# A change to a kernel

A Trainium2 kernel in raw Bass. Each change is traced through the code before it is run; then its result is given, and at the end why.

## The inputs

From the reference program:

~~~python
D_MODEL = 1024
BATCH = 1
SEQ = 128
DEPTH = 2
DEC_BATCH = 1
DEC_SEQ = 128
PAST_LEN = 128
GRID_W = 64
N_EVEN = (DEPTH + 1) // 2
N_ODD = DEPTH // 2
N_HEADS_A = D_MODEL // 256
HEAD_DIM_A = 64
VAL_DIM_A = 2 * HEAD_DIM_A
MIX_A = N_HEADS_A * VAL_DIM_A
QK_W = N_HEADS_A * 2 * HEAD_DIM_A
SG_GROUPS = 4
SG_CHUNK = 128
SG_DIM = (D_MODEL - MIX_A) // SG_GROUPS
MIX_B = SG_GROUPS * SG_DIM
IN_W = 2 * QK_W + MIX_A + 2 * MIX_B
POOL_WINDOWS = (2, 4, 8, 16)
POOL_DIM = D_MODEL // len(POOL_WINDOWS)
N_EXPERTS = 16
N_EXPERT_GROUPS = 4
EXPERTS_PER_GROUP = N_EXPERTS // N_EXPERT_GROUPS
TOP_K = 2
D_FF_EXPERT = D_MODEL // 2
ROPE_BASE = 10000.0
Q_BLOCK = 128
N_MOD = 6
EPS = 1e-6
kernel_name = 'hybrid_diffusion_prefix_trunk_step'
~~~

The reference program's inputs, by name, type and shape:

~~~text
x_prompt: float32 [1, 128, 1024]
x_sample: float32 [1, 128, 1024]
cache_k: float32 [1, 1, 128, 4, 2, 64]
cache_v: float32 [1, 1, 128, 4, 128]
c: float32 [1, 1024]
c_ctx: float32 [1024]
norm1_g: float32 [2, 1024]
norm2_g: float32 [2, 1024]
w_ada: float32 [2, 1024, 6144]
b_ada: float32 [2, 6144]
w_in: float32 [1, 1024, 2560]
w_out: float32 [1, 1024, 1024]
q_norm_g: float32 [1, 64]
k_norm_g: float32 [1, 64]
lam_q1: float32 [1, 64]
lam_k1: float32 [1, 64]
lam_q2: float32 [1, 64]
lam_k2: float32 [1, 64]
subln_g: float32 [1, 128]
sg_w: float32 [1, 4, 128, 128]
sg_b: float32 [1, 4, 128]
pool_w: float32 [1, 4, 256, 256]
pool_scale: float32 [1, 1024]
router_w: float32 [1024, 16]
router_b: float32 [16]
w_gate: float32 [2, 16, 1024, 512]
w_up: float32 [2, 16, 1024, 512]
w_down: float32 [2, 16, 512, 1024]
~~~

## The kernel

This version passes the check below. Parts that the changes do not touch are left out, as marked.

~~~python
from contextlib import ExitStack
import math
import numpy as np
import concourse.bass as bass
from concourse import mybir
F32 = mybir.dt.float32
I32 = mybir.dt.int32
BF16 = mybir.dt.bfloat16
ALU = mybir.AluOpType
ACT = mybir.ActivationFunctionType
AX_X = mybir.AxisListType.X
P = 128
D = 1024
KD = D // P
NS = 2
H, DH = 4, 64
NE = 16
FF = 512
KF = FF // P
CAP = 64
NTILE = NS * P // CAP
SLOT = 4096
NSLOT = 9
LAM0 = 0.8 - 0.6 * math.exp(0.0)
EPS = 1e-6
NPART = 3
BIG = 1.0e30
GRID_W = 64
WINDOWS = (2, 4, 8, 16)
SH1, SC1, G1, SH2, SC2, G2 = range(6)
C_ID, C_UP, C_ONE, C_POOL = 0, 128, 256, 384
C_SEL = C_POOL + 4 * P
C_CMP = C_SEL + 2 * P
C_IOTA = C_CMP + NE
C_RANK = C_IOTA + NTILE * CAP
C_COS = C_RANK + 20
C_SIN = C_COS + 64
C_PART = C_SIN + 64
C_N = C_PART + NPART - 1
# ... lines 40 to 66 left out
NPAIR = NE // 2
PAIR_UNITS = 6
def ring_plan():
    filled, last = [0] * NSLOT, [None] * NSLOT
# ... lines 71 to 78 left out
        for kind, u, slot in plan:
# ... lines 80 to 83 left out
        last = [None] * NSLOT
# ... lines 85 to 87 left out
def trunk_kernel(nc, x_prompt, x_sample, cache_k, cache_v, c, c_ctx, norm1_g, norm2_g, w_ada, b_ada,
# ... lines 89 to 92 left out
    with ExitStack() as ctx:
        def sb(name, shape, dt=F32):
            return ctx.enter_context(nc.sbuf_tensor(name, shape, dt))
        def sem(name):
            return ctx.enter_context(nc.semaphore(name))
        ring = sb("ring", [P, NSLOT * SLOT])
        x = sb("x", [P, NS, D])
        h = sb("h", [P, NS, D])
        hT = sb("hT", [P, KD, NS * P])
        modp = sb("modp", [P, 3, 512], BF16)
        sel_b = sb("sel_b", [P, NS * P], BF16)
        tab = sb("tab", [P, C_N])
        gam = sb("gam", [P, D])
        bada = sb("bada", [32, 512])
        condT = sb("condT", [P, KD, 32])
        cond = sb("cond", [P, NS, KD])
        rwp = sb("rwp", [P, KD, 32])
        zero_b = sb("zero_b", [P, 512], BF16)
        rb = sb("rb", [P, NE])
        work = sb("work", [P, 3840])
        st = sb("st", [P, 9 * 8])
        rt = sb("rt", [P, 11 * 32 + 48])
        posm = sb("posm", [P, NS, NE + 2])
        gt = sb("gt", [P, NS, NE + 2])
        cnt = sb("cnt", [1, NPAIR], I32)
        vecs = sb("vecs", [P, 2 * 64 + P + 4 + 4])
        bank = [ctx.enter_context(nc.psum_tensor(f"bank{i}", [P, 512], F32)) for i in range(8)]
        def col(a, n):
            return tab[:, a:a + n]
        ident, upper, ones = col(C_ID, P), col(C_UP, P), col(C_ONE, P)
        def slot(i, n=SLOT):
            return ring[:, i * SLOT:i * SLOT + n]
        at = [4 * SLOT]
        def take(n):
            at[0] += n
            assert at[0] <= 7 * SLOT
            return ring[:, at[0] - n:at[0]]
        qk = take(2048).rearrange("p (s t n) -> p s t n", s=NS, t=2)
        vv = take(1024).rearrange("p (s n) -> p s n", s=NS)
# ... lines 132 to 144 left out
        tmp = work[:, 2048:2560]
        xs = work[:, 0:1024]
        xg = work[:, 1024:2048].rearrange("p (k s) -> p k s", k=KD)
        act = work[:, 2048:2560]
        actT = work[:, 2560:3072].rearrange("p (k s) -> p k s", k=KF)
        ysb = work[:, 2048:3072].rearrange("p (q n) -> p q n", q=2)
        STg = work[:, 3072:3328].rearrange("p (s t) -> p s t", s=NS)
        S = work[:, 3328:3584].rearrange("p (s c) -> p s c", s=NS)
        Sg = work[:, 3584:3840].rearrange("p (s c) -> p s c", s=NS)
        gate = work[:, 1024:2048].rearrange("p (q n) -> p q n", q=2)
        rest = work[:, 2048:2560]
        lgT = work[:, 3072:3328]
        rw = work[:, 3072:3200].rearrange("p (k e) -> p k e", k=KD)
        pscale = work[:, 0:1024]
        sq_junk = work[:, 2560:3584]
        hTf = hT[:, :, :].rearrange("p k t -> p (k t)")
        o_xg = hTf[:, 0:1024].rearrange("p (k s) -> p k s", k=KD)
        o_S = hTf[:, 1024:1280].rearrange("p (s c) -> p s c", s=NS)
        o_Sg = hTf[:, 1280:1536].rearrange("p (s c) -> p s c", s=NS)
        lams = work[:, 2560:2816]
        qg, kg, subg = vecs[:, 0:64], vecs[:, 64:128], vecs[:, 128:256]
        lamv, sgbT = vecs[:, 256:260], vecs[:, 260:264]
        ssq = st[:, 0:8]
        qss = st[:, 8:16]
        oss = st[:, 16:24]
        mx = st[:, 24:40].rearrange("p (s c h) -> p s c h", s=NS, c=2)
        esum = st[:, 40:56].rearrange("p (s c h) -> p s c h", s=NS, c=2)
        w_landed = [sem(f"w_landed{i}") for i in range(NSLOT)]
        first_in, attn_in, gam_in, ps_in = sem("first_in"), sem("attn_in"), sem("gam_in"), sem("ps_in")
# ... lines 174 to 188 left out
        res_ready, gate_sb, res_used, x_ready = sem("res_ready"), sem("gate_sb"), sem("res_used"), sem("x_ready")
        lgT_psum, lgT_sb = sem("lgT_psum"), sem("lgT_sb")
        logit_psum, router_exp, chosen, pos_psum, routed = (sem("logit_psum"), sem("router_exp"),
                                                            sem("chosen"), sem("pos_psum"), sem("routed"))
# ... lines 193 to 199 left out
        ovf_pe, ovf_act, ovf_dve = sem("ovf_pe"), sem("ovf_act"), sem("ovf_dve")
# ... lines 201 to 203 left out
        def expert_weights(w, l, e, n):
            flat = w.rearrange("l e (p k) f -> (l e) p (k f)", k=n)
            return flat[bass.ds(NE * l + e, 1), :, :].rearrange("a p n -> p (a n)")
# ... lines 207 to 211 left out
        def _(eng):
            def wait_used(name):
                kind, u = name
                if kind == "ada":
                    eng.wait_ge(ada_done, u // 4 + 1)
                elif kind == "win":
                    eng.wait_ge(win_psum, 2 * u + 2)
                elif kind == "wout":
                    eng.wait_ge(res_ready, u + 3)
                else:
                    eng.wait_ge(pool_done, 1)
            def unit(name):
# ... lines 224 to 227 left out
                if kind == "pool":
                    dst = slot(i, 2048).rearrange("p (m n) -> p m n", m=8)
                    eng.dma_start(dst, pool_v).then_inc(w_landed[i], 16)
                    return
                src = {"ada": lambda: ada_v[u // 12, :, :, 512 * (u % 12):512 * (u % 12) + 512],
                       "win": lambda: win_v[:, :, 512 * u:512 * u + 512],
                       "wout": lambda: wout_v[:, :, 512 * u:512 * u + 512]}[kind]()
                eng.dma_start(slot(i).rearrange("p (k n) -> p k n", k=KD), src).then_inc(w_landed[i], 16)
            def wait_expert_unit(l, n, it):
                done = (gate_done, up_done, down_done)[n % PAIR_UNITS // 2]
                eng.wait_ge(done, 3 * it + (NPAIR * l + n // PAIR_UNITS + 1))
            def load_pair(l, p, it):
                start, _, last_unit = LAYER[l]
                for j in range(PAIR_UNITS):
                    n = PAIR_UNITS * p + j
                    i = (start + n) % NSLOT
                    if n >= NSLOT:
                        wait_expert_unit(l, n - NSLOT, it)
                    elif last_unit[i]:
                        wait_used(last_unit[i])
# ... lines 248 to 251 left out
                    w, k = ((w_gate, KD), (w_up, KD), (w_down, KF))[j // 2]
                    eng.dma_start(slot(i), expert_weights(w, l, 6 * it + (2 * p + j % 2), k)).then_inc(w_landed[i], 16)
            for dst, src in ((cond[:, 0, :], c_ctx.rearrange("(p k) -> p k", k=KD)),
                             (cond[:, 1, :], c[0].rearrange("(p k) -> p k", k=KD)),
                             (bada[0:24, :], b_ada.rearrange("l (u n) -> (l u) n", n=512)),
                             (bada[24:32, :], b_ada[0].rearrange("(u n) -> u n", n=512)[0:8, :])):
                eng.dma_start(dst, src).then_inc(first_in, 16)
            eng.dma_start(tab[:, :], table[:, :]).then_inc(tab_in, 16)
            for name in first_units:
# ... lines 261 to 264 left out
            for l in range(2):
                load_pair(l, 0, 0)
                load_pair(l, 1, 0)
                with eng.Fori(0, 2) as it:
                    for p in range(2, 5):
                        load_pair(l, p, it)
                if l == 0:
                    for n, name in enumerate(second_units):
                        if n < NSLOT:
                            wait_expert_unit(0, NPAIR * PAIR_UNITS - NSLOT + n, 0)
                        unit(name)
            for s, y in enumerate((y_prompt, y_sample)):
                eng.wait_ge(x_ready, 7 + s)
                eng.dma_start(y[0], x[:, s, :]).then_inc(y_out, 16)
            eng.wait_ge(y_out, 32)
        @block.gpsimd
        def _(eng):
            eng.wait_ge(qk_ready, 3)
            eng.dma_start(state_k[0, 0].rearrange("t h c d -> t (h c d)"), qk[:, 0, 1, :]).then_inc(state_out, 16)
            eng.wait_ge(win_evac, 5)
            eng.dma_start(state_v[0, 0].rearrange("t h d -> t (h d)"), vv[:, 0, :]).then_inc(state_out, 16)
            eng.wait_ge(state_out, 32)
        def mod_unit(j, hf):
            return 2 * j + hf
        @block.tensor
        def _(eng):
            mm = nc.tensor.matmul
            def ada_batch(b, chunks=range(KD)):
                if b >= 2:
                    eng.wait_ge(mod_ready, b - 1)
                ws = []
                for g in range(4):
                    i, fill, _ = UNIT["ada", 4 * b + g]
                    eng.wait_ge(w_landed[i], 16 * fill)
                    ws.append(slot(i).rearrange("p (k n) -> p k n", k=KD))
                out = bank[6 + b % 2]
                for k in chunks:
                    for g in range(4):
                        mm(out[32 * g:32 * g + 32, :], condT[:, k, :], ws[g][:, k, :],
                           start=k == 0, stop=False, skip_group_check=True)
                if KD - 1 not in chunks:
                    return
                for g in range(4):
                    a = 4 * b + g
                    last = mm(out[32 * g:32 * g + 2 * NPART, :],
                              ident[0:32, a:a + 1].broadcast_to([32, 2 * NPART]), bada[:, :],
                              start=False, stop=True, skip_group_check=True)
                last.then_inc(ada_done, 1)
            def broadcast_mod(out, l, j, hf, s):
                u = mod_unit(j, hf)
                g = u % 4
                eng.wait_ge(mod_ready, 3 * l + u // 4 + 1)
                return mm(out, sel_b[32 * g:32 * g + 32, s * P:(s + 1) * P],
                          modp[32 * g:32 * g + 32, u // 4 % 3, :], start=True, stop=True)
            def norm_scales(n):
                for cc in range(4):
                    if cc >= 2:
                        eng.wait_ge(sc_used, 4 * n + cc - 1)
                    broadcast_mod(bank[6 + cc % 2][:, :], n // 2, 3 * (n % 2) + 1, cc % 2,
                                  cc // 2).then_inc(sc_ready, 1)
            def norm_shifts(n):
                for cc in range(4):
                    broadcast_mod(bank[cc][:, :], n // 2, 3 * (n % 2), cc % 2, cc // 2).then_inc(sh_ready, 1)
            def transpose_rows(cidx, wait_source):
                for ii in range(4 * cidx, 4 * cidx + 4):
                    s, j = (ii % 4) // 2, ii % 2
                    wait_source(s)
                    if ii >= 2:
                        eng.wait_ge(tr_done, ii - 1)
                    for kk in range(4):
                        last = nc.tensor.transpose(bank[4 + j][:, kk * P:(kk + 1) * P],
                                                   h[:, s, 4 * j + kk::KD], ident)
                    last.then_inc(tr_psum, 1)
            def residual_gates(r, l, j):
                for ri in range(4 * r, 4 * r + 4):
                    if ri % 4 >= 2:
                        eng.wait_ge(gate_sb, ri - 1)
                    broadcast_mod(bank[4 + ri % 2][:, :], l, j, ri % 2, (ri % 4) // 2).then_inc(res_ready, 1)
            def route(l):
# ... lines 344 to 364 left out
                mm(bank[6][:, 96:112], ones, m0, start=True, stop=False)
                mm(bank[6][:, 96:112], ones, m1, start=False, stop=True).then_inc(pos_psum, 1)
            def gather(src, q):
                for s in range(NS):
                    last = mm(bank[6 + q][:, :], src[:, s, :], h[:, s, 512 * q:512 * q + 512],
                              start=s == 0, stop=s == NS - 1)
                return last
            def gathered_transposes():
                for k in range(KD):
                    last = nc.tensor.transpose(bank[4 + k // 4][:, (k % 4) * P:(k % 4 + 1) * P], xs[:, k::KD], ident)
                return last
            def side_by_side(out, lhs, wa, wb, nk):
                for k in range(nk):
                    for q, w in enumerate((wa, wb)):
                        last = mm(out[CAP * q:CAP * (q + 1), :], lhs[:, k, CAP * q:CAP * (q + 1)], w(k),
                                  start=k == 0, stop=k == nk - 1, skip_group_check=True)
                return last
            def project(out, lhs, slots):
                v = [slot(i).rearrange("p (k f) -> p k f", k=KD) for i in slots]
                return side_by_side(out, lhs, lambda k: v[0][:, k, :], lambda k: v[1][:, k, :], KD)
            def down(slots, q):
                v = [slot(i).rearrange("p (k d) -> p k d", k=KF) for i in slots]
                cs = slice(512 * q, 512 * q + 512)
                return side_by_side(bank[6 + q], actT, lambda k: v[0][:, k, cs], lambda k: v[1][:, k, cs], KF)
            def activation_transposes():
                for k in range(KF):
                    last = nc.tensor.transpose(bank[4][:, k * P:(k + 1) * P], act[:, k::KF], ident)
                return last
            def scatter_transposes(sg):
                for s in range(NS):
                    last = nc.tensor.transpose(bank[5][:, s * P:(s + 1) * P], sg[:, s, :], ident)
                return last
            def scatter():
                for s in range(NS):
                    for q in range(2):
                        last = mm(bank[2 * s + q][:, :], STg[:, s, :], ysb[:, q, :], start=False, stop=False,
                                  skip_group_check=True)
                return last
            def pair(l, p, it=None):
                start, filled, _ = LAYER[l]
                ln = NPAIR * l
                t = 0 if it is None else 3 * it
                first = it is None and p == 0
                slots, landed = [], []
                for j in range(PAIR_UNITS):
                    n = PAIR_UNITS * p + j
                    i = (start + n) % NSLOT
                    slots.append(i)
                    fills = filled[i] + 1 + sum((start + m) % NSLOT == i for m in range(n))
                    landed.append(16 * fills if it is None else 32 * it + 16 * fills)
                def wait_unit(*js):
                    for j in js:
                        eng.wait_ge(w_landed[slots[j]], landed[j])
                def tile(q):
                    base = 18 * (ln + p) + 6 * q + (0 if it is None else 54 * it)
                    eng.wait_ge(ovf_dve, base + 1)
                    gather(o_S, 0)
                    gather(o_S, 1).then_inc(ovf_pe, 1)
                    eng.wait_ge(ovf_dve, base + 2)
                    gathered_transposes().then_inc(ovf_pe, 1)
                    eng.wait_ge(ovf_dve, base + 3)
                    project(bank[4], o_xg, slots[0:2])
                    project(bank[5], o_xg, slots[2:4]).then_inc(ovf_pe, 1)
                    eng.wait_ge(ovf_dve, base + 4)
                    activation_transposes()
                    scatter_transposes(o_Sg).then_inc(ovf_pe, 1)
                    eng.wait_ge(ovf_dve, base + 5)
                    down(slots[4:6], 0)
                    down(slots[4:6], 1).then_inc(ovf_pe, 1)
                    eng.wait_ge(ovf_dve, base + 6)
                    scatter().then_inc(ovf_pe, 1)
                n = eng.value_load(cnt[0:1, bass.ds(t + p, 1)], min_val=0, max_val=NS * P)
                eng.wait_ge(xg_act, t + (9 * l + p + 1))
                eng.wait_ge(xg_dve, t + (9 * l + p + 1))
                with eng.If(n > CAP):
                    wait_unit(*range(PAIR_UNITS))
                    tile(0)
                    with eng.If(n > 2 * CAP):
                        tile(1)
                        tile(2)
                    with eng.Else():
                        eng.wait_ge(ovf_pe, 18 * (ln + p) + 6 + (0 if it is None else 54 * it))
                        eng.sem_inc(ovf_pe, 12)
                    eng.nop()
                with eng.Else():
                    eng.sem_inc(ovf_pe, 18)
                wait_unit(0, 1)
                project(bank[4], xg, slots[0:2]).then_inc(gate_done, 1)
                wait_unit(2, 3)
                project(bank[5], xg, slots[2:4]).then_inc(up_done, 1)
                eng.wait_ge(S_ready, t + (9 * l + p + 2))
                gather(S, 0).then_inc(gat_done, 1)
                eng.wait_ge(Sg_ready, t + (ln + p + 1))
                eng.wait_ge(act_ready, t + (ln + p + 1))
                activation_transposes().then_inc(actT_psum, 1)
                scatter_transposes(Sg).then_inc(actT_psum, 1)
                gather(S, 1).then_inc(gat_done, 1)
                wait_unit(4, 5)
                eng.wait_ge(actT_ready, t + (ln + p + 1))
                eng.wait_ge(xs_ready, 2 * t + (2 * (9 * l + p + 2) - 1))
                down(slots[4:6], 0).then_inc(down_half, 1)
                eng.wait_ge(xs_ready, 2 * t + 2 * (9 * l + p + 2))
                down(slots[4:6], 1).then_inc(down_done, 1)
                eng.wait_ge(ST_ready, t + (ln + p + 1))
                gathered_transposes().then_inc(xgT_psum, 1)
                eng.wait_ge(y_act, t + (ln + p + 1))
                eng.wait_ge(y_dve, t + (ln + p + 1))
                scatter().then_inc(scat_done, 1)
            def moe(l):
                eng.wait_ge(routed, l + 1)
                eng.wait_ge(S_ready, 9 * l + 1)
                gather(S, 0).then_inc(gat_done, 1)
                gather(S, 1).then_inc(gat_done, 1)
                eng.wait_ge(xs_ready, 2 * (9 * l + 1))
                gathered_transposes().then_inc(xgT_psum, 1)
                pair(l, 0)
                pair(l, 1)
# ... lines 482 to 525 left out
            def score(b, s, cmap, heads):
                keys, n = (kTp, P) if s == 0 else (kTs, 2 * P)
                r = slice(64 * cmap, 64 * cmap + 64)
                for q, hh in enumerate(heads):
                    last = mm(bank[b][:, q * n:(q + 1) * n], qT[r, s, hh, :], keys[r, hh, :], start=True, stop=True)
                return last
# ... lines 532 to 619 left out
        def _(eng):
            eng.dma_start(gam[:, :], norm1_g[0:1, :].broadcast_to([P, D])).then_inc(gam_in, 16)
            for dst, src in ((ck, cache_k[0, 0].rearrange("t h c d -> t (h c d)")),
                             (cv, cache_v[0, 0].rearrange("t h d -> t (h d)")),
# ... lines 624 to 633 left out
                             (rw[:, :, :], router_w.rearrange("(p k) e -> p k e", k=KD))):
                eng.dma_start(dst, src).then_inc(attn_in, 16)
            def evac(dst, b, cols=slice(0, 512)):
                return eng.activation(dst, b[:, cols], ACT.Copy)
            def evac_mod(b):
                eng.wait_ge(ada_done, b + 1)
                evac(modp[:, b % 3, :], bank[6 + b % 2]).then_inc(mod_first, 1)
            def squares(n):
                for s in range(NS):
                    if n:
                        eng.wait_ge(x_ready, 2 * (n - 1) + s + 1)
                    eng.activation(hTf[:, s * D:(s + 1) * D], x[:, s, :], ACT.Square,
                                   accum_out=ssq[:, 2 * n + s:2 * n + s + 1]).then_inc(ss_ready, 1)
            def evac_gates(r):
                for ri in range(4 * r, 4 * r + 4):
                    eng.wait_ge(res_ready, ri + 1)
                    if ri % 4 >= 2:
                        eng.wait_ge(res_used, ri - 1)
                    evac(gate[:, ri % 2, :], bank[4 + ri % 2]).then_inc(gate_sb, 1)
            def evac_transposes(cidx):
                for ii in range(4 * cidx, 4 * cidx + 4):
                    s, j = (ii % 4) // 2, ii % 2
                    eng.wait_ge(tr_psum, ii + 1)
                    eng.activation(hT[:, 4 * j:4 * j + 4, s * P:(s + 1) * P],
                                   bank[4 + j][:, :].rearrange("p (k t) -> p k t", k=4),
                                   ACT.Copy).then_inc(tr_done, 1)
            def pair(l, p, it=None):
                ln = NPAIR * l
                t = 0 if it is None else 3 * it
                n = eng.value_load(cnt[0:1, bass.ds(t + p, 1)], min_val=0, max_val=NS * P)
                def tile(q):
                    eng.wait_ge(ovf_pe, 18 * (ln + p) + 6 * q + 3 + (0 if it is None else 54 * it))
                    eng.activation(act, bank[4][:, :], ACT.Silu).then_inc(ovf_act, 1)
                with eng.If(n > CAP):
                    tile(0)
                    with eng.If(n > 2 * CAP):
                        tile(1)
                        tile(2)
                    with eng.Else():
                        eng.wait_ge(ovf_act, 3 * (ln + p) + 1 + (0 if it is None else 9 * it))
                        eng.sem_inc(ovf_act, 2)
                    eng.nop()
                with eng.Else():
                    eng.sem_inc(ovf_act, 3)
                eng.wait_ge(gate_done, t + (ln + p + 1))
                eng.activation(act, bank[4][:, :], ACT.Silu).then_inc(silu_done, 1)
                for q in range(2):
                    eng.wait_ge(gat_done, 2 * t + (2 * (9 * l + p + 1) + q + 1))
                    evac(xs[:, 512 * q:512 * q + 512], bank[6 + q]).then_inc(xs_ready, 1)
                eng.wait_ge(down_half, t + (ln + p + 1))
                evac(ysb[:, 0, :], bank[6]).then_inc(y_act, 1)
                eng.wait_ge(xgT_psum, t + (9 * l + p + 2))
                evac(work[:, 1024:1536], bank[4]).then_inc(xg_act, 1)
            def moe(l):
                eng.wait_ge(logit_psum, l + 1)
                eng.activation(rt[:, 0:32], bank[6][:, 0:32], ACT.Exp, scale=-1.0).then_inc(router_exp, 1)
                for q in range(2):
                    eng.wait_ge(gat_done, 2 * 9 * l + q + 1)
                    evac(xs[:, 512 * q:512 * q + 512], bank[6 + q]).then_inc(xs_ready, 1)
                eng.wait_ge(xgT_psum, 9 * l + 1)
                evac(work[:, 1024:1536], bank[4]).then_inc(xg_act, 1)
                eng.wait_ge(routed, l + 1)
                pair(l, 0)
                pair(l, 1)
                with eng.Fori(0, 2) as it:
                    for p in range(2, 5):
                        pair(l, p, it)
            def load_gamma(v, used):
                eng.wait_ge(gam_used, used)
                eng.dma_start(gam[:, :], v.broadcast_to([P, D])).then_inc(gam_in, 16)
            eng.wait_ge(first_in, 16 * 4)
            eng.wait_ge(zeroed, 1)
            for i in range(NPART):
                eng.activation(condT[:, :, NS * i:NS * (i + 1)].rearrange("p k s -> p s k"), cond[:, :, :],
                               ACT.Silu).then_inc(cond_ready, 1)
            eng.wait_ge(x_in, 32)
            squares(0)
# ... lines 711 to 713 left out
            for i in range(10):
                u, s = i // 2, i % 2
                eng.wait_ge(win_psum, i + 1)
                dst = (qk[:, s, 0, :], qk[:, s, 1, :], vv[:, s, :], gu[:, s, :], gv[:, s, :])[u]
                eng.activation(dst, bank[i % 2][:, :], ACT.Copy if u < 3 else ACT.Gelu_apprx_tanh).then_inc(win_evac, 1)
            load_gamma(norm2_g[0:1, :], 1)
            for i in (2, 3):
                eng.wait_ge(qkT_psum, i + 1)
                dst = qT[:, 1, :, :] if i == 2 else kTs[:, :, P:2 * P]
                eng.activation(dst, bank[2 + i][:, :].rearrange("p (h t) -> p h t", h=H), ACT.Copy).then_inc(qkT_act, 1)
            eng.wait_ge(lam_dots, 1)
            eng.activation(lamv[:, 2:4], lamv[:, 0:2], ACT.Exp).then_inc(lam_exp, 1)
# ... lines 726 to 734 left out
            for i, dst in enumerate((work[:, 0:512], work[:, 1024:1536], work[:, 1536:2048])):
                eng.wait_ge(aT_psum, i + 1)
                evac(dst, bank[i]).then_inc(aT_sb, 1)
            for s in range(NS):
                eng.wait_ge(o_psum, s + 1)
# ... lines 740 to 750 left out
            moe(0)
            eng.wait_ge(scat_done, NPAIR)
            eng.dma_start(pscale, pool_scale[0:1, :].broadcast_to([P, D])).then_inc(ps_in, 16)
            eng.wait_ge(xg_dve, 9)
            evac_gates(1)
            squares(2)
            evac_mod(3)
            for ii in range(4):
                s, j = ii // 2, ii % 2
                eng.wait_ge(dT_psum, ii + 1)
                eng.activation(hT[:, 4 * j:4 * j + 4, s * P:(s + 1) * P],
                               bank[4 + j][:, :].rearrange("p (k t) -> p k t", k=4), ACT.Copy).then_inc(dT_sb, 1)
            load_gamma(norm2_g[1:2, :], 3)
            evac_mod(4)
# ... lines 765 to 772 left out
        def _(eng):
            steps = [0]
            def chain(ins):
                steps[0] += 1
                ins.then_inc(dve_step, 1)
                eng.wait_ge(dve_step, steps[0])
            def rstd(v, n):
                w = v.shape[1]
                y, t = st[:, 56:56 + w], st[:, 64:64 + w]
                chain(eng.tensor_scalar(v, v, 1.0 / n, EPS, ALU.mult, ALU.add))
                chain(eng.tensor_scalar(t.bitcast(I32), v.bitcast(I32), 1, None, ALU.logical_shift_right))
                chain(eng.tensor_scalar(y.bitcast(I32), t.bitcast(I32), -1.0, float(0x5f3759df), ALU.mult, ALU.add))
                for i in range(3):
                    chain(eng.tensor_tensor(t, y, y, ALU.mult))
                    chain(eng.scalar_tensor_tensor(t, t, -0.5, v, ALU.mult, ALU.mult))
                    chain(eng.scalar_tensor_tensor(v if i == 2 else y, t, 1.5, y, ALU.add, ALU.mult))
            def split(b):
                eng.wait_ge(mod_first, b + 1)
                v, part = bank[6 + b % 2][:, :], modp[:, b % 3, :]
                chain(eng.scalar_tensor_tensor(rest, part, col(C_PART, 1), v, ALU.mult, ALU.add))
                chain(eng.tensor_copy(part, rest))
                eng.scalar_tensor_tensor(part, part, col(C_PART + 1, 1), rest, ALU.mult,
                                         ALU.add).then_inc(mod_ready, 1)
                eng.wait_ge(mod_ready, b + 1)
# ... lines 797 to 840 left out
            def r2(a, n=16):
                return rt[:, a:a + 2 * n].rearrange("p (s e) -> p s e", s=NS)
            def bcast(ap, shape):
                return ap.broadcast_to(shape)
            def first_of(out, v, m, w, rank, n):
                shape = [P, NS, n]
                chain(eng.tensor_reduce(m, v, axis=AX_X, op=ALU.max))
                chain(eng.tensor_tensor(w, v, m.unsqueeze(2).broadcast_to(shape), ALU.is_equal))
                chain(eng.tensor_tensor(w, w, rank.unsqueeze(1).broadcast_to(shape), ALU.mult))
                chain(eng.tensor_reduce(m, w, axis=AX_X, op=ALU.max))
                chain(eng.tensor_tensor(out, w, m.unsqueeze(2).broadcast_to(shape), ALU.is_equal))
            def route(l):
# ... lines 853 to 864 left out
                for s in range(NS):
# ... lines 866 to 869 left out
                    chain(eng.tensor_tensor(ps[:, :, 5:6], vs[:, :, 1:2], vs[:, :, 2:3], ALU.add))
                chain(eng.tensor_reduce(gs, pair, axis=AX_X, op=ALU.max))
                first_of(g1h, gs, m, w4, col(C_RANK + 16, 4), 4)
                chain(eng.tensor_copy(ing.rearrange("p s (g e) -> p s g e", g=4),
                                      g1h.unsqueeze(3).broadcast_to([P, NS, 4, 4])))
                chain(eng.tensor_tensor(sel, sel, ing, ALU.mult))
                chain(eng.tensor_scalar(ing, ing, 1.0, BIG, ALU.subtract, ALU.mult))
                chain(eng.tensor_tensor(sel, sel, ing, ALU.add))
                first_of(one1, sel, m, w16, col(C_RANK, 16), 16)
                chain(eng.scalar_tensor_tensor(sel, one1, -4.0 * BIG, sel, ALU.mult, ALU.add))
                first_of(one2, sel, m, w16, col(C_RANK, 16), 16)
                eng.tensor_tensor(mask, one1, one2, ALU.add).then_inc(chosen, 1)
                eng.wait_ge(chosen, l + 1)
                chain(eng.tensor_tensor(w16, mask, sc, ALU.mult))
                chain(eng.tensor_reduce(m, w16, axis=AX_X, op=ALU.add))
                chain(eng.reciprocal(m, m))
                chain(eng.tensor_tensor(gt[:, :, 0:NE], w16, m.unsqueeze(2).broadcast_to([P, NS, NE]), ALU.mult))
                eng.wait_ge(pos_psum, l + 1)
                pp = bank[6][:, 64:96].rearrange("p (s e) -> p s e", s=NS)
                chain(eng.scalar_tensor_tensor(w16, pp, 1.0, mask, ALU.add, ALU.mult))
                chain(eng.tensor_scalar(posm[:, :, 0:NE], w16, 1.0, None, ALU.subtract))
                eng.tensor_reduce(cnt[:, :], bank[6][0:1, 96:112].rearrange("p (a b) -> p a b", b=2), axis=AX_X,
                                  op=ALU.max).then_inc(routed, 1)
                eng.wait_ge(routed, l + 1)
            def one_hot(dst, e, q):
                shape = [P, NS, 2, CAP]
                return eng.tensor_tensor(dst.rearrange("p s (e c) -> p s e c", e=2),
                                         posm[:, :, bass.ds(e, 2)].unsqueeze(3).broadcast_to(shape),
                                         col(C_IOTA + q * CAP, CAP).unsqueeze(1).unsqueeze(1).broadcast_to(shape),
                                         ALU.is_equal)
            def pair(l, p, it=None):
                ln = NPAIR * l
                t = 0 if it is None else 3 * it
                e = 2 * p if it is None else 6 * it + 2 * p
                n = eng.value_load(cnt[0:1, bass.ds(t + p, 1)], min_val=0, max_val=NS * P)
                def tile(q):
                    base = 18 * (ln + p) + 6 * q + (0 if it is None else 54 * it)
                    one_hot(o_S, e, q + 1)
                    one_hot(o_Sg, e, q + 1)
                    eng.drain()
                    v = o_Sg.rearrange("p s (e c) -> p s e c", e=2)
                    eng.tensor_tensor(v, v, gt[:, :, bass.ds(e, 2)].unsqueeze(3).broadcast_to([P, NS, 2, CAP]),
                                      ALU.mult).then_inc(ovf_dve, 1)
                    eng.wait_ge(ovf_pe, base + 1)
                    eng.tensor_copy(xs[:, 0:512], bank[6][:, :])
                    eng.tensor_copy(xs[:, 512:1024], bank[7][:, :]).then_inc(ovf_dve, 1)
                    eng.wait_ge(ovf_pe, base + 2)
                    eng.tensor_copy(hTf[:, 0:512], bank[4][:, :])
                    eng.tensor_copy(hTf[:, 512:1024], bank[5][:, :]).then_inc(ovf_dve, 1)
                    eng.wait_ge(ovf_act, 3 * (ln + p) + q + 1 + (0 if it is None else 9 * it))
                    eng.tensor_tensor(act, act, bank[5][:, :], ALU.mult).then_inc(ovf_dve, 1)
                    eng.wait_ge(ovf_pe, base + 4)
                    eng.tensor_copy(work[:, 2560:3072], bank[4][:, :])
                    eng.tensor_copy(work[:, 3072:3328], bank[5][:, 0:256]).then_inc(ovf_dve, 1)
                    eng.wait_ge(ovf_pe, base + 5)
                    eng.tensor_copy(ysb[:, 0, :], bank[6][:, :])
                    eng.tensor_copy(ysb[:, 1, :], bank[7][:, :]).then_inc(ovf_dve, 1)
                with eng.If(n > CAP):
                    tile(0)
                    with eng.If(n > 2 * CAP):
                        tile(1)
                        tile(2)
                    with eng.Else():
                        eng.wait_ge(ovf_dve, 18 * (ln + p) + 6 + (0 if it is None else 54 * it))
                        eng.sem_inc(ovf_dve, 12)
                    eng.nop()
                with eng.Else():
                    eng.sem_inc(ovf_dve, 18)
                eng.wait_ge(gat_done, 2 * t + 2 * (9 * l + p + 1))
                one_hot(S, e + 2, 0).then_inc(S_ready, 1)
                one_hot(Sg, e, 0).then_inc(Sg_half, 1)
                eng.wait_ge(Sg_half, t + (ln + p + 1))
                v = Sg.rearrange("p s (e c) -> p s e c", e=2)
                eng.tensor_tensor(v, v, gt[:, :, bass.ds(e, 2)].unsqueeze(3).broadcast_to([P, NS, 2, CAP]),
                                  ALU.mult).then_inc(Sg_ready, 1)
                eng.wait_ge(silu_done, t + (ln + p + 1))
                eng.wait_ge(up_done, t + (ln + p + 1))
                eng.tensor_tensor(act, act, bank[5][:, :], ALU.mult).then_inc(act_ready, 1)
                eng.wait_ge(actT_psum, 2 * t + (2 * (ln + p) + 1))
                eng.tensor_copy(work[:, 2560:3072], bank[4][:, :]).then_inc(actT_ready, 1)
                eng.wait_ge(actT_psum, 2 * t + (2 * (ln + p) + 2))
                eng.tensor_copy(work[:, 3072:3328], bank[5][:, 0:256]).then_inc(ST_ready, 1)
                eng.wait_ge(down_done, t + (ln + p + 1))
                eng.tensor_copy(ysb[:, 1, :], bank[7][:, :]).then_inc(y_dve, 1)
                eng.wait_ge(xgT_psum, t + (9 * l + p + 2))
                eng.tensor_copy(work[:, 1536:2048], bank[5][:, :]).then_inc(xg_dve, 1)
            def moe(l):
                route(l)
                one_hot(S, 0, 0).then_inc(S_ready, 1)
                eng.wait_ge(xgT_psum, 9 * l + 1)
                eng.tensor_copy(work[:, 1536:2048], bank[5][:, :]).then_inc(xg_dve, 1)
                pair(l, 0)
                pair(l, 1)
                with eng.Fori(0, 2) as it:
                    for p in range(2, 5):
                        pair(l, p, it)
# ... lines 966 to 970 left out
            eng.wait_ge(tab_in, 16)
            eng.tensor_copy(sel_b[:, :], col(C_SEL, NS * P)).then_inc(sel_ready, 1)
            eng.wait_ge(cond_ready, NPART)
            norm(0, ())
            eng.wait_ge(attn_in, 16 * 13)
            eng.tensor_copy(rwp[:, :, 0:NE], rw[:, :, :]).then_inc(rw_ready, 1)
            chain(eng.tensor_tensor(lams[:, 0:128], lams[:, 0:128], lams[:, 128:256], ALU.mult))
            eng.tensor_reduce(lamv[:, 0:2], lams[:, 0:128].rearrange("p (a n) -> p a n", a=2), axis=AX_X,
# ... lines 979 to 1013 left out
            for i, dst in enumerate((qT[:, 0, :, :], kTp)):
                eng.wait_ge(qkT_psum, i + 1)
                eng.tensor_copy(dst, bank[2 + i][:, :].rearrange("p (h t) -> p h t", h=H)).then_inc(qkT_dve, 1)
            for g, (s, b0, heads) in enumerate(((0, 0, 4), (1, 2, 2), (1, 4, 2))):
                eng.wait_ge(score_psum, g + 1)
# ... lines 1019 to 1057 left out
_INS = ['x_prompt', 'x_sample', 'cache_k', 'cache_v', 'c', 'c_ctx', 'norm1_g', 'norm2_g', 'w_ada', 'b_ada',
        'w_in', 'w_out', 'q_norm_g', 'k_norm_g', 'lam_q1', 'lam_k1', 'lam_q2', 'lam_k2', 'subln_g',
        'sg_w', 'sg_b', 'pool_w', 'pool_scale', 'router_w', 'router_b', 'w_gate', 'w_up', 'w_down']
_OUTS = [(1, P, D), (1, P, D), (1, 1, P, H, 2, DH), (1, 1, P, H, 2 * DH)]
def kernel(**inputs):
# ... lines 1063 to 1068 left out
    for name in _INS:
# ... lines 1070 to 1072 left out
        args.append(nc.dram_tensor(f"in_{name}_dram", a.shape, _mybir.dt.from_np(a.dtype), kind="ExternalInput").ap())
    t = constant_table()
    arrays["in_table_dram"] = t
    args.append(nc.dram_tensor("in_table_dram", t.shape, _mybir.dt.float32, kind="ExternalInput").ap())
    for i, shape in enumerate(_OUTS):
        args.append(nc.dram_tensor(f"out_{i}_dram", shape, _mybir.dt.float32, kind="ExternalOutput").ap())
# ... lines 1079 to 1082 left out
~~~

## The check

Each version is built for the chip and then run in the instruction-level simulator with its race detector on. The run must end, and the outputs must be finite and agree with the reference within bounds. A version can fail by a data race, a semaphore race, a deadlock, NaN or inf, wrong values, a read of memory that it has not written, or a refusal by the build. The simulator fills memory that was never written with NaN and refuses most reads of bytes that still belong to an earlier tile.

## Change 1, to the kernel above

~~~diff
--- before.py
+++ after.py
@@ -114,7 +114,7 @@
         rt = sb("rt", [P, 11 * 32 + 48])
         posm = sb("posm", [P, NS, NE + 2])
         gt = sb("gt", [P, NS, NE + 2])
-        cnt = sb("cnt", [1, NPAIR], I32)
+        cnt = sb("cnt", [1, NE + NPAIR], I32)
         vecs = sb("vecs", [P, 2 * 64 + P + 4 + 4])
         bank = [ctx.enter_context(nc.psum_tensor(f"bank{i}", [P, 512], F32)) for i in range(8)]
         def col(a, n):
@@ -158,7 +158,8 @@
         pscale = work[:, 0:1024]
         sq_junk = work[:, 2560:3584]
         hTf = hT[:, :, :].rearrange("p k t -> p (k t)")
-        o_xg = hTf[:, 0:1024].rearrange("p (k s) -> p k s", k=KD)
+        o_xg = hTf[:, 0:512].rearrange("p (k s) -> p k s", k=4)
+        o_up = hTf[0:CAP, 512:1024]
         o_S = hTf[:, 1024:1280].rearrange("p (s c) -> p s c", s=NS)
         o_Sg = hTf[:, 1280:1536].rearrange("p (s c) -> p s c", s=NS)
         lams = work[:, 2560:2816]
@@ -284,6 +285,34 @@
             eng.wait_ge(win_evac, 5)
             eng.dma_start(state_v[0, 0].rearrange("t h d -> t (h d)"), vv[:, 0, :]).then_inc(state_out, 16)
             eng.wait_ge(state_out, 32)
+        def overflow(eng, own, per_tile, l, p, it, tile):
+            t = 0 if it is None else 3 * it
+            e0 = 2 * p if it is None else 6 * it + 2 * p
+            per_expert = 3 * per_tile
+            base = 2 * per_expert * (NPAIR * l + p)
+            def so_far(n):
+                return base + n if it is None else 6 * per_expert * it + (base + n)
+            n = eng.value_load(cnt[0:1, bass.ds(t + (NE + p), 1)], min_val=0, max_val=NS * P)
+            with eng.If(n > CAP):
+                for j in range(2):
+                    if j:
+                        eng.wait_ge(own, so_far(per_expert))
+                        eng.nop()
+                    ne = eng.value_load(cnt[0:1, bass.ds(e0 + j, 1)], min_val=0, max_val=NS * P)
+                    with eng.If(ne > CAP):
+                        tile(j, 0)
+                        with eng.If(ne > 2 * CAP):
+                            tile(j, 1)
+                            tile(j, 2)
+                        with eng.Else():
+                            eng.wait_ge(own, so_far(per_expert * j + per_tile))
+                            eng.sem_inc(own, 2 * per_tile)
+                        eng.nop()
+                    with eng.Else():
+                        eng.sem_inc(own, per_expert)
+                    eng.nop()
+            with eng.Else():
+                eng.sem_inc(own, 2 * per_expert)
         def mod_unit(j, hf):
             return 2 * j + hf
         @block.tensor
@@ -415,39 +444,50 @@
                 def wait_unit(*js):
                     for j in js:
                         eng.wait_ge(w_landed[slots[j]], landed[j])
-                def tile(q):
-                    base = 18 * (ln + p) + 6 * q + (0 if it is None else 54 * it)
+                def tile(j, q):
+                    base = 36 * (ln + p) + 18 * j + 6 * q + (0 if it is None else 108 * it)
+                    wg, wu = [slot(slots[i + j]).rearrange("p (k f) -> p k f", k=KD) for i in (0, 2)]
+                    wd = slot(slots[4 + j]).rearrange("p (k d) -> p k d", k=KF)
+                    wait_unit(j, 2 + j, 4 + j)
                     eng.wait_ge(ovf_dve, base + 1)
-                    gather(o_S, 0)
-                    gather(o_S, 1).then_inc(ovf_pe, 1)
+                    for q2 in range(2):
+                        for s in range(NS):
+                            last = mm(bank[6][CAP * q2:CAP * (q2 + 1), :], o_S[:, s, CAP * q2:CAP * (q2 + 1)],
+                                      h[:, s, :].rearrange("p (m k) -> p k m", k=KD)[:, 4 * q2:4 * q2 + 4, :],
+                                      start=s == 0, stop=s == NS - 1, skip_group_check=True)
+                    last.then_inc(ovf_pe, 1)
                     eng.wait_ge(ovf_dve, base + 2)
-                    gathered_transposes().then_inc(ovf_pe, 1)
+                    for k in range(4):
+                        last = nc.tensor.transpose(bank[4][:, k * P:(k + 1) * P], xs[:, k * P:(k + 1) * P], ident)
+                    last.then_inc(ovf_pe, 1)
                     eng.wait_ge(ovf_dve, base + 3)
-                    project(bank[4], o_xg, slots[0:2])
-                    project(bank[5], o_xg, slots[2:4]).then_inc(ovf_pe, 1)
+                    for k in range(KD):
+                        lhs = o_xg[:, k % 4, CAP * (k // 4):CAP * (k // 4 + 1)]
+                        for q2, w in enumerate((wg, wu)):
+                            last = mm(bank[4][CAP * q2:CAP * (q2 + 1), :], lhs, w[:, k, :],
+                                      start=k == 0, stop=k == KD - 1, skip_group_check=True)
+                    last.then_inc(ovf_pe, 1)
                     eng.wait_ge(ovf_dve, base + 4)
                     activation_transposes()
                     scatter_transposes(o_Sg).then_inc(ovf_pe, 1)
                     eng.wait_ge(ovf_dve, base + 5)
-                    down(slots[4:6], 0)
-                    down(slots[4:6], 1).then_inc(ovf_pe, 1)
+                    for k in range(KF):
+                        for q2 in range(2):
+                            last = mm(bank[6][CAP * q2:CAP * (q2 + 1), :], actT[:, k, 0:CAP],
+                                      wd[:, k, 512 * q2:512 * q2 + 512],
+                                      start=k == 0, stop=k == KF - 1, skip_group_check=True)
+                    last.then_inc(ovf_pe, 1)
                     eng.wait_ge(ovf_dve, base + 6)
-                    scatter().then_inc(ovf_pe, 1)
-                n = eng.value_load(cnt[0:1, bass.ds(t + p, 1)], min_val=0, max_val=NS * P)
+                    for q2 in range(2):
+                        rows = slice(CAP * q2, CAP * (q2 + 1))
+                        for s in range(NS):
+                            last = mm(bank[2 * s + q2][:, :], STg[rows, s, :], ysb[rows, 0, :],
+                                      start=False, stop=False, skip_group_check=True)
+                    last.then_inc(ovf_pe, 1)
                 eng.wait_ge(xg_act, t + (9 * l + p + 1))
                 eng.wait_ge(xg_dve, t + (9 * l + p + 1))
-                with eng.If(n > CAP):
-                    wait_unit(*range(PAIR_UNITS))
-                    tile(0)
-                    with eng.If(n > 2 * CAP):
-                        tile(1)
-                        tile(2)
-                    with eng.Else():
-                        eng.wait_ge(ovf_pe, 18 * (ln + p) + 6 + (0 if it is None else 54 * it))
-                        eng.sem_inc(ovf_pe, 12)
-                    eng.nop()
-                with eng.Else():
-                    eng.sem_inc(ovf_pe, 18)
+                eng.nop()
+                overflow(eng, ovf_pe, 6, l, p, it, tile)
                 wait_unit(0, 1)
                 project(bank[4], xg, slots[0:2]).then_inc(gate_done, 1)
                 wait_unit(2, 3)
@@ -660,21 +700,11 @@
             def pair(l, p, it=None):
                 ln = NPAIR * l
                 t = 0 if it is None else 3 * it
-                n = eng.value_load(cnt[0:1, bass.ds(t + p, 1)], min_val=0, max_val=NS * P)
-                def tile(q):
-                    eng.wait_ge(ovf_pe, 18 * (ln + p) + 6 * q + 3 + (0 if it is None else 54 * it))
-                    eng.activation(act, bank[4][:, :], ACT.Silu).then_inc(ovf_act, 1)
-                with eng.If(n > CAP):
-                    tile(0)
-                    with eng.If(n > 2 * CAP):
-                        tile(1)
-                        tile(2)
-                    with eng.Else():
-                        eng.wait_ge(ovf_act, 3 * (ln + p) + 1 + (0 if it is None else 9 * it))
-                        eng.sem_inc(ovf_act, 2)
-                    eng.nop()
-                with eng.Else():
-                    eng.sem_inc(ovf_act, 3)
+                def tile(j, q):
+                    eng.wait_ge(ovf_pe, 36 * (ln + p) + 18 * j + 6 * q + 3 + (0 if it is None else 108 * it))
+                    eng.activation(act, bank[4][:, :], ACT.Silu)
+                    eng.activation(o_up, bank[4][CAP:2 * CAP, :], ACT.Copy).then_inc(ovf_act, 1)
+                overflow(eng, ovf_act, 1, l, p, it, tile)
                 eng.wait_ge(gate_done, t + (ln + p + 1))
                 eng.activation(act, bank[4][:, :], ACT.Silu).then_inc(silu_done, 1)
                 for q in range(2):
@@ -888,8 +918,9 @@
                 pp = bank[6][:, 64:96].rearrange("p (s e) -> p s e", s=NS)
                 chain(eng.scalar_tensor_tensor(w16, pp, 1.0, mask, ALU.add, ALU.mult))
                 chain(eng.tensor_scalar(posm[:, :, 0:NE], w16, 1.0, None, ALU.subtract))
-                eng.tensor_reduce(cnt[:, :], bank[6][0:1, 96:112].rearrange("p (a b) -> p a b", b=2), axis=AX_X,
-                                  op=ALU.max).then_inc(routed, 1)
+                eng.tensor_copy(cnt[:, 0:NE], bank[6][0:1, 96:112])
+                eng.tensor_reduce(cnt[:, NE:NE + NPAIR], bank[6][0:1, 96:112].rearrange("p (a b) -> p a b", b=2),
+                                  axis=AX_X, op=ALU.max).then_inc(routed, 1)
                 eng.wait_ge(routed, l + 1)
             def one_hot(dst, e, q):
                 shape = [P, NS, 2, CAP]
@@ -901,40 +932,30 @@
                 ln = NPAIR * l
                 t = 0 if it is None else 3 * it
                 e = 2 * p if it is None else 6 * it + 2 * p
-                n = eng.value_load(cnt[0:1, bass.ds(t + p, 1)], min_val=0, max_val=NS * P)
-                def tile(q):
-                    base = 18 * (ln + p) + 6 * q + (0 if it is None else 54 * it)
-                    one_hot(o_S, e, q + 1)
-                    one_hot(o_Sg, e, q + 1)
+                def tile(j, q):
+                    base = 36 * (ln + p) + 18 * j + 6 * q + (0 if it is None else 108 * it)
+                    shape = [P, NS, 2, CAP]
+                    for dst in (o_S, o_Sg):
+                        eng.tensor_tensor(dst.rearrange("p s (e c) -> p s e c", e=2),
+                                          posm[:, :, bass.ds(e + j, 1)].unsqueeze(3).broadcast_to(shape),
+                                          col(C_IOTA + (q + 1) * CAP, CAP).unsqueeze(1).unsqueeze(1).broadcast_to(shape),
+                                          ALU.is_equal)
                     eng.drain()
                     v = o_Sg.rearrange("p s (e c) -> p s e c", e=2)
-                    eng.tensor_tensor(v, v, gt[:, :, bass.ds(e, 2)].unsqueeze(3).broadcast_to([P, NS, 2, CAP]),
+                    eng.tensor_tensor(v, v, gt[:, :, bass.ds(e + j, 1)].unsqueeze(3).broadcast_to(shape),
                                       ALU.mult).then_inc(ovf_dve, 1)
                     eng.wait_ge(ovf_pe, base + 1)
-                    eng.tensor_copy(xs[:, 0:512], bank[6][:, :])
-                    eng.tensor_copy(xs[:, 512:1024], bank[7][:, :]).then_inc(ovf_dve, 1)
+                    eng.tensor_copy(xs[:, 0:512], bank[6][:, :]).then_inc(ovf_dve, 1)
                     eng.wait_ge(ovf_pe, base + 2)
-                    eng.tensor_copy(hTf[:, 0:512], bank[4][:, :])
-                    eng.tensor_copy(hTf[:, 512:1024], bank[5][:, :]).then_inc(ovf_dve, 1)
-                    eng.wait_ge(ovf_act, 3 * (ln + p) + q + 1 + (0 if it is None else 9 * it))
-                    eng.tensor_tensor(act, act, bank[5][:, :], ALU.mult).then_inc(ovf_dve, 1)
+                    eng.tensor_copy(hTf[:, 0:512], bank[4][:, :]).then_inc(ovf_dve, 1)
+                    eng.wait_ge(ovf_act, 6 * (ln + p) + 3 * j + q + 1 + (0 if it is None else 18 * it))
+                    eng.tensor_tensor(act[0:CAP, :], act[0:CAP, :], o_up, ALU.mult).then_inc(ovf_dve, 1)
                     eng.wait_ge(ovf_pe, base + 4)
                     eng.tensor_copy(work[:, 2560:3072], bank[4][:, :])
                     eng.tensor_copy(work[:, 3072:3328], bank[5][:, 0:256]).then_inc(ovf_dve, 1)
                     eng.wait_ge(ovf_pe, base + 5)
-                    eng.tensor_copy(ysb[:, 0, :], bank[6][:, :])
-                    eng.tensor_copy(ysb[:, 1, :], bank[7][:, :]).then_inc(ovf_dve, 1)
-                with eng.If(n > CAP):
-                    tile(0)
-                    with eng.If(n > 2 * CAP):
-                        tile(1)
-                        tile(2)
-                    with eng.Else():
-                        eng.wait_ge(ovf_dve, 18 * (ln + p) + 6 + (0 if it is None else 54 * it))
-                        eng.sem_inc(ovf_dve, 12)
-                    eng.nop()
-                with eng.Else():
-                    eng.sem_inc(ovf_dve, 18)
+                    eng.tensor_copy(ysb[:, 0, :], bank[6][:, :]).then_inc(ovf_dve, 1)
+                overflow(eng, ovf_dve, 6, l, p, it, tile)
                 eng.wait_ge(gat_done, 2 * t + 2 * (9 * l + p + 1))
                 one_hot(S, e + 2, 0).then_inc(S_ready, 1)
                 one_hot(Sg, e, 0).then_inc(Sg_half, 1)
~~~

### Trace

1. The diff, hunk by hunk.
- `cnt` grows from 8 to 24 int32.
- `o_xg` shrinks to `hTf[:, 0:512]` viewed as 4 chunks. `o_up = hTf[0:CAP, 512:1024]` is new.
- `overflow(...)` is new. It loads the pair maximum at `cnt[NE+p]` and then each expert's count, and it settles `own`.
- PE `tile(j, q)` handles one expert. It uses banks 6, 4 and 5 and the accumulators in banks 0 to 3, with a new layout. The `xg_act`/`xg_dve` waits stay and a `nop` is added.
- ACT `tile` gains a copy from bank 4 rows 64:128 into `o_up`.
- `route` on DVE writes `cnt[0:16]` by copy and `cnt[16:24]` by reduce.
- DVE `tile(j, q)` builds both halves of `o_S`/`o_Sg` for one expert and uses bases of 36/18/6.

2. SBUF space, per partition in bytes: ring 147456; `x`, `h`, `hT` 24576; `modp` 3072; `sel_b` 512; `tab` 1574*4 = 6296; `gam` 4096; `bada` 2048; `condT` 1024; `cond` 64; `rwp` 1024; `zero_b` 1024; `rb` 64; `work` 15360; `st` 288; `rt` 1600; `posm` and `gt` 288; `cnt` 96; `vecs` 1056. The total is 209944. The Trainium skill's SBUF page gives about 208 KiB usable, which is 212992. About 3 KB remain.

3. Are the `cnt` indices in range and written? `t + (NE + p)` runs from 16 and 17, through 18..20 (it=0, p=2..4), to 21..23 (it=1). The last element is 23 of 24. `e0 + j` ends at 6+8+1 = 15. The copy fills 0:16 from bank 6 columns 96:112, and the reduce fills 16:24. Only the reduce carries `routed`, but both run on the strict FIFO DVE queue and write disjoint bytes, so the later completion covers the copy. PE waits `routed` in `moe`, as does ACT, and DVE waits it at the end of `route`. For layer 1's overwrite, every layer 0 load on PE and ACT precedes work whose completions DVE awaited in the last pair (`gate_done` through `silu_done`).

4. Semaphore totals. PE increments per tile: gather, transposes, project, the transposes with `scatter_transposes`, down, scatter, which is 6. DVE: the `o_Sg` product, `xs`, `hTf`, the `act` product, the bank 4/5 copies, `ysb`, which is also 6. ACT: 1. With per_expert 18 and a pair worth 36, pair 0 has base 0 for j=0 and 18 for j=1. Pair p=3 at it=1, l=0 gives 108+108 = 216, and its absolute pair is 6, with 6*36 = 216. The last pair of layer 1 is 36*12+108 = 540, which is 15*36. ACT uses 6 per pair and 18 per trip, and 6*3 = 18 matches.

5. Skipped paths. Expert 0 small and expert 1 large: `sem_inc(own, 18)`, then `wait_ge(own, so_far(18))` is met, then tile(1,0) takes base+18+1..6. The inner Else waits `18*1 + 6` and adds 12, giving 36. Expert 0 large and expert 1 small: 6+12, then 18, also 36. Both small: 36 at once. Three tiles: 18 per expert. Every engine reads the same counts, so the branches agree. Values stay exact.

6. Can a wait be met by the wrong increment? The chain is DVE +1, PE +1, DVE +2, PE +2, DVE +3, PE +3, ACT +1, DVE +4, PE +4, DVE +5, PE +5, DVE +6, PE +6. Each step waits on the previous one. The sequencer's `sem_inc` of 12 comes after a wait on its own sixth increment. The j=1 side has `wait_ge(own, so_far(per_expert))` before any possible sequencer increment, so an engine-attached increment of expert 0 is not pending. No second increment can satisfy these waits.

7. Gather arithmetic. `h[:, s, :]` as `(m k) -> k m`, chunks 4*q2..4*q2+3, gives 4*128 = 512 columns into bank 6 rows 64*q2. Row r, column k*128+m holds feature 8m+k, and rows 64:128 hold features 8m+k+4. Transposing `xs[:, k*P:(k+1)*P]` puts m on partitions, with slots 0:64 for chunk k and 64:128 for chunk k+4. `lhs = o_xg[:, k % 4, CAP*(k//4):...]` picks chunk k; for k=5 that is chunk 1, columns 64:128. The weights are stored `(p k) f`, so `w[:, 5, :]` is feature 8p+5, which matches.

8. Project. Bank 4 rows 0:64 receive gate and rows 64:128 receive up. The two groups are open together in one bank with `start` on each. The Trainium skill's PSUM page says `first_mm` clears only the quadrants written, so quadrants 0-1 and 2-3 do not disturb each other. Gather and down in bank 6 use the same partition split.

9. ACT and `o_up`. Silu covers all 128 rows, so rows 64:128 of `act` are finite junk. The copy reads bank 4 partitions 64:128 and writes SBUF partitions 0:64, both quadrant starts with 64 partitions. ACT may read PSUM and write SBUF. The increment sits on the copy, which is last in a FIFO queue. DVE waits `6*(ln+p) + 3*j + q + 1`, and then reads `act[0:CAP]` and `o_up`, both from partition 0, so there is no differing-quadrant hazard.

10. Who else touches `hTf[0:64, 512:1024]`? The previous tile's reader is the DVE product, which signals base+4; ACT's next write follows PE +3 of the next tile, which follows that. Before the first tile, PE's router reads of `hT` lie ahead on PE's in-order queue, and `ovf_pe` base+3 comes after them. `o_S` begins at 1024 and `o_xg` ends at 512, so nothing overlaps.

11. Down and scatter. `act[:, k::KF]` gives `actT[:, k, 0:64]` for the real slots; junk columns 64:128 are never read. `wd[:, k, 512*q2:...]` fills bank 6 with output halves in row halves. `ysb[:, 0, :]` aliases `act`, which PE finished reading at +4. `STg` rows 0:64 and 64:128 are both the expert's gated one-hot, because both halves were broadcast. Scatter q2=1 multiplies `STg[64:128]` with `ysb[64:128, 0]` into banks 1 and 3, the columns 512:1024.

12. Could the two 64-row scatter tiles collide? q2=0 writes banks 0 and 2, q2=1 writes banks 1 and 3. Different row tiles never share a bank here. The two matmuls adjacent on one row tile also use distinct banks. The neighbouring full-row matmuls use banks 4 or 6.

13. DVE reuse. The next `o_S`/`o_Sg` write comes after waits on PE +4 and +5, while their readers were +1 and +4. `STg` and `actT` are rewritten after the next +4, past the previous scatter. `eng.drain()` still separates the one-hots from the product. `posm` and `gt` at `ds(e + j, 1)` reach 15 of 18, and the size-one axis is broadcast to 2 with step 0. The `xs` write at +1 follows PE's earlier transposes.

14. Removed waits. `wait_unit(*range(PAIR_UNITS))` becomes `wait_unit(j, 2+j, 4+j)`, exactly the slots `wg`, `wu`, `wd` read. The remaining units are awaited later in the unchanged path. Bank 5 is no longer read by the DVE product, and bank 7 is unused in tiles. The bank 4/5 evacuations of the pair before are covered by `xg_act` and `xg_dve`, and bank 6 by `y_act`.

15. Remaining doubts are builder ones: a 3-D moving view against a 2-D output of equal size, and more `value_load` registers. The Trainium skill does not state a rule for either, and no printed line shows a refusal. Parts of `route`, `moe` and `constant_table` are unseen, but the indices used from them are unchanged in kind.

16. Weighing. No fault was found. The riskiest new access is ACT's write of `o_up`, closed by `eng.wait_ge(ovf_pe, 36 * (ln + p) + 18 * j + 6 * q + 3 + ...)` before it and the `ovf_act` wait after it. The forecast is that the version passes.

Verdict before the run: it passes the check (chance of passing: 82 in 100).

### Result

The version passed the check.

## Why change 1 passed

A near version failed with a data race:

~~~text
RaceCondition: Single-core race (core 0)
READ(ring) without proper synchronization with prior op WRITE(ring) that updates w_landed2 to 64, but this READ only waited on w_landed2 >= 48. The prior op is SDMA packets on HWDGE queue of SP (qSPDynamicHW) engines 0,1,2,3,4,5,6,7,8,9,10,11,12,13,14,15 (#33 on engine 0).
Prior Instruction I-106 :  SP DMACopy wait:S[res_ready]>=3 out=[dt.float32@ring_set+8192:[[36864, 128], [1, 4096]]] in=[dt.float32@in_w_gate_dram_set+1572864:[[4096, 128], [1, 4096]]] queue=qSPDynamicHW mode=Copy oob_is_err=True cce_op=AluOpType.bypass single_packet=False ant_dge_precooked=True  update:S[w_landed2]+=16
[cut]
~~~

From that version to this one:

~~~diff
--- before.py
+++ after.py
@@ -449,4 +449,5 @@
                     wg, wu = [slot(slots[i + j]).rearrange("p (k f) -> p k f", k=KD) for i in (0, 2)]
                     wd = slot(slots[4 + j]).rearrange("p (k d) -> p k d", k=KF)
+                    wait_unit(j, 2 + j, 4 + j)
                     eng.wait_ge(ovf_dve, base + 1)
                     for q2 in range(2):
~~~

The new per-expert `tile(j, q)` reads three weight slots: `wg`, `wu` and `wd`, from `slots[j]`, `slots[2 + j]` and `slots[4 + j]`. It runs inside `overflow(...)`, before the ordinary `wait_unit(0, 1)`, `wait_unit(2, 3)` and `wait_unit(4, 5)`. Only `wait_unit(j, 2 + j, 4 + j)` orders those reads after the loads. The kernel before the change had `wait_unit(*range(PAIR_UNITS))` ahead of `tile(0)`.

The near version lacks just that line and raced. Its message names a write into `ring` at 8192, which is slot 2. The source offset 1572864 is 3 × 524288 elements, so the data is the gate weight of expert 3 in layer 0. That is pair 1, `j = 1`, unit n = 7. The fill raises `w_landed2` to 64, while the read had waited only for 48, the previous fill. No earlier unit m < 7 of the layer shares that slot, so `landed[1]` is 64, and the restored line waits for exactly that. The message is cut before the reader. Likely it is the project matmul on `wg` in `tile(1, 0)`.

The rule comes from the message. The Trainium skill's DMA page agrees: only the full increment of 16 shows that a load's data has landed. The `ovf_dve` waits order PE against DVE, and carry nothing about the weight DMA.

On a chip. No chip run of this version is shown, and a pass in the simulator leaves that open.

The trace in hindsight. The forecast was right. Step 14 decided it: `wait_unit(*range(PAIR_UNITS))` became `wait_unit(j, 2+j, 4+j)`, "exactly the slots `wg`, `wu`, `wd` read". The near run shows what that line prevents, although step 16 ranked `o_up` as riskier. Step 10 leans on the left-out body of `route` for the router's reads of `hT`, and step 3 leans partly on left-out lines of the `moe` functions. The pass settles step 15's doubts about the build: the 3-D moving view and the additional `value_load` calls were accepted. It does not show how many overflow branches the test inputs took. The near message does show that a weight read with too small a wait was reached.

To carry over. When a conditional path is rewritten to read only some of the ring slots, list every slot it reads and check that a wait for that slot's current fill comes before the read inside the path, since waits placed after the branch do not protect it.
